# Starting the output projection's first operand splits at the end of the attention block, with recounted semaphores in the mixer-output stage

A Trainium2 kernel in raw Bass, reviewed for correctness before it was run.

## The reference

~~~python
import math
import jax
import jax.numpy as jnp
from jax import lax
import numpy as np
D_MODEL = 1024
BATCH = 1
SEQ = 1024
DEPTH = 2
CHUNK = 64
HEAD_DIM = 64
A_Q_HEADS = 8
A_KV_HEADS = 2
A_WINDOW = 128
A_WINDOW_CHUNKS = A_WINDOW // CHUNK
B_HEADS = 8
SB_BLOCK = 128
C_HEADS = 16
C_LEFT_CHUNKS = 8
C_REL_CLIP = 256
C_REL_SIZE = (CHUNK - 1) + C_REL_CLIP + 1
T5_BUCKETS = 32
T5_MAX_DIST = 128
N_GROUPS = 4
EXPERTS_PER_GROUP = 8
N_EXPERTS = N_GROUPS * EXPERTS_PER_GROUP
D_EXPERT = 512
MOE_TOP_K = 2
MOE_BLOCK = 128
DEEPNORM_ALPHA = (2 * DEPTH) ** 0.25
DEEPNORM_BETA = (8 * DEPTH) ** -0.25
LN_EPS = 1e-5
NEG_INF = -1e30
N_EVEN = (DEPTH + 1) // 2
N_ODD = DEPTH // 2
A_Q_W = A_Q_HEADS * HEAD_DIM
A_KV_W = A_KV_HEADS * HEAD_DIM
B_W = B_HEADS * HEAD_DIM
AB_SPLIT_SIZES = (A_Q_W, A_KV_W, A_KV_W, B_W, B_W, B_W)
AB_IN = sum(AB_SPLIT_SIZES)
AB_OUT = A_Q_W + B_W
C_W = C_HEADS * HEAD_DIM
kernel_name = "hybrid_swa_stickbreak_chunkattn_hmoe"
def layer_norm(x, g, b):
    xf = x.astype(jnp.float32)
    mu = jnp.mean(xf, axis=-1, keepdims=True)
    var = jnp.mean(jnp.square(xf - mu), axis=-1, keepdims=True)
    y = (xf - mu) * lax.rsqrt(var + LN_EPS) * g.astype(jnp.float32) + b.astype(jnp.float32)
    return y.astype(x.dtype)
def t5_bucket(rel):
    nb = T5_BUCKETS // 2
    max_exact = nb // 2
    ret = jnp.where(rel > 0, nb, 0)
    n = jnp.abs(rel)
    nf = jnp.maximum(n, 1).astype(jnp.float32)
    large = max_exact + (jnp.log(nf / max_exact) / math.log(T5_MAX_DIST / max_exact)
                         * (nb - max_exact)).astype(jnp.int32)
    large = jnp.minimum(large, nb - 1)
    return ret + jnp.where(n < max_exact, n, large)
def swa_sink_attention(q, k, v, sinks, t5_bias):
    b, s = q.shape[0], q.shape[1]
    nc = s // CHUNK
    grp = A_Q_HEADS // A_KV_HEADS
    band = A_WINDOW_CHUNKS * CHUNK
    qc = q.reshape(b, nc, CHUNK, A_KV_HEADS, grp, HEAD_DIM)
    def band_of(t):
        tc = t.reshape(b, nc, CHUNK, A_KV_HEADS, HEAD_DIM)
        parts = [jnp.pad(tc, ((0, 0), (n, 0), (0, 0), (0, 0), (0, 0)))[:, :nc]
                 for n in range(A_WINDOW_CHUNKS - 1, -1, -1)]
        return jnp.concatenate(parts, axis=2)
    kb, vb = band_of(k), band_of(v)
    scores = jnp.einsum('bcqkgd,bcskd->bckgqs', qc, kb).astype(jnp.float32) * HEAD_DIM ** -0.5
    qi = jnp.arange(CHUNK)
    kj = jnp.arange(band)
    rel = (kj[None, :] - (band - CHUNK)) - qi[:, None]
    bias = t5_bias[t5_bucket(rel)].astype(jnp.float32)
    bias = jnp.transpose(bias, (2, 0, 1)).reshape(A_KV_HEADS, grp, CHUNK, band)
    key_pos = jnp.arange(nc)[:, None] * CHUNK - (band - CHUNK) + kj[None, :]
    valid = (key_pos >= 0)[None, :, None, None, None, :]
    scores = jnp.where(valid, scores + bias, NEG_INF)
    sink = sinks.astype(jnp.float32).reshape(A_KV_HEADS, grp)[None, None, :, :, None, None]
    m = jnp.maximum(jnp.max(scores, axis=-1, keepdims=True), sink)
    p = jnp.exp(scores - m)
    probs = p / (jnp.sum(p, axis=-1, keepdims=True) + jnp.exp(sink - m))
    out = jnp.einsum('bckgqs,bcskd->bcqkgd', probs.astype(vb.dtype), vb)
    return out.reshape(b, s, A_Q_W)
def stick_breaking_attention(q, k, v):
    b, s = q.shape[0], q.shape[1]
    nblk = s // SB_BLOCK
    scale = HEAD_DIM ** -0.5
    qh = jnp.transpose(q, (0, 2, 1, 3)).astype(jnp.float32)
    kh = jnp.transpose(k, (0, 2, 1, 3)).astype(jnp.float32)
    vh = jnp.transpose(v, (0, 2, 1, 3))
    q_blocks = jnp.transpose(qh.reshape(b, B_HEADS, nblk, SB_BLOCK, HEAD_DIM), (2, 0, 1, 3, 4))
    key_pos = jnp.arange(s)
    def one_block(args):
        qb, i = args
        z = jnp.einsum('bhqd,bhsd->bhqs', qb, kh) * scale
        qpos = i * SB_BLOCK + jnp.arange(SB_BLOCK)
        causal = (key_pos[None, :] < qpos[:, None])[None, None]
        log_keep = jnp.where(causal, jax.nn.log_sigmoid(-z), 0.0)
        later = lax.cumsum(log_keep, axis=3, reverse=True) - log_keep
        w = jnp.where(causal, jnp.exp(jax.nn.log_sigmoid(z) + later), 0.0)
        return jnp.einsum('bhqs,bhsd->bhqd', w.astype(vh.dtype), vh)
    out = lax.map(one_block, (q_blocks, jnp.arange(nblk)))
    return jnp.transpose(out, (1, 0, 3, 2, 4)).reshape(b, s, B_W)
def chunk_band_attention(q, k, v, rel_table):
    b, s = q.shape[0], q.shape[1]
    nc = s // CHUNK
    left = C_LEFT_CHUNKS * CHUNK
    band = left + CHUNK
    kp = jnp.pad(k, ((0, 0), (left, 0), (0, 0), (0, 0)))
    vp = jnp.pad(v, ((0, 0), (left, 0), (0, 0), (0, 0)))
    qi = jnp.arange(CHUNK)
    kj = jnp.arange(band)
    dist = qi[:, None] + left - kj[None, :]
    idx = jnp.clip(dist, -(CHUNK - 1), C_REL_CLIP) + (CHUNK - 1)
    bias = rel_table[:, idx].astype(jnp.float32)
    scale = HEAD_DIM ** -0.5
    def one_chunk(c):
        start = c * CHUNK
        qc = lax.dynamic_slice_in_dim(q, start, CHUNK, axis=1)
        kc = lax.dynamic_slice_in_dim(kp, start, band, axis=1)
        vc = lax.dynamic_slice_in_dim(vp, start, band, axis=1)
        sc = jnp.einsum('bqhd,bshd->bhqs', qc, kc).astype(jnp.float32) * scale + bias
        valid = (start - left + kj) >= 0
        sc = jnp.where(valid[None, None, None, :], sc, NEG_INF)
        p = jax.nn.softmax(sc, axis=-1)
        return jnp.einsum('bhqs,bshd->bqhd', p.astype(vc.dtype), vc)
    out = lax.map(one_chunk, jnp.arange(nc))
    return jnp.transpose(out, (1, 0, 2, 3, 4)).reshape(b, s, C_W)
def ab_mixer(x, w_in, w_out, sinks, t5_bias):
    b, s, _ = x.shape
    proj = x @ w_in
    splits = list(np.cumsum(AB_SPLIT_SIZES)[:-1])
    qa, ka, va, qb, kb, vb = jnp.split(proj, splits, axis=-1)
    ya = swa_sink_attention(qa.reshape(b, s, A_Q_HEADS, HEAD_DIM),
                            ka.reshape(b, s, A_KV_HEADS, HEAD_DIM),
                            va.reshape(b, s, A_KV_HEADS, HEAD_DIM), sinks, t5_bias)
    yb = stick_breaking_attention(qb.reshape(b, s, B_HEADS, HEAD_DIM),
                                  kb.reshape(b, s, B_HEADS, HEAD_DIM),
                                  vb.reshape(b, s, B_HEADS, HEAD_DIM))
    return jnp.concatenate([ya, yb], axis=-1) @ w_out
def c_mixer(x, w_in, w_out, rel_table):
    b, s, _ = x.shape
    q, k, v = jnp.split(x @ w_in, 3, axis=-1)
    y = chunk_band_attention(q.reshape(b, s, C_HEADS, HEAD_DIM),
                             k.reshape(b, s, C_HEADS, HEAD_DIM),
                             v.reshape(b, s, C_HEADS, HEAD_DIM), rel_table)
    return y @ w_out
def hier_moe(x, w_group, b_group, w_router, b_router, w_gate, w_up, w_down):
    b, s, d = x.shape
    n = b * s
    xt = x.reshape(n, d)
    g_logits = (xt @ w_group).astype(jnp.float32) + b_group.astype(jnp.float32)
    g_prob = jax.nn.softmax(g_logits, axis=-1)
    g_sel = jnp.argmax(g_logits, axis=-1)
    g_gate = jnp.take_along_axis(g_prob, g_sel[:, None], axis=1)
    e_logits = jnp.einsum('nd,gde->nge', xt, w_router).astype(jnp.float32) + b_router.astype(jnp.float32)
    e_logits = jnp.take_along_axis(e_logits, g_sel[:, None, None], axis=1)[:, 0]
    top_val, top_idx = lax.top_k(e_logits, MOE_TOP_K)
    weights = g_gate * jax.nn.softmax(top_val, axis=-1)
    expert_ids = g_sel[:, None] * EXPERTS_PER_GROUP + top_idx
    n_pairs = n * MOE_TOP_K
    tok = jnp.repeat(jnp.arange(n, dtype=jnp.int32), MOE_TOP_K)
    eid = expert_ids.reshape(-1).astype(jnp.int32)
    wt = weights.reshape(-1)
    order = jnp.argsort(eid)
    se = eid[order]
    counts = jnp.bincount(eid, length=N_EXPERTS)
    padded = ((counts + MOE_BLOCK - 1) // MOE_BLOCK) * MOE_BLOCK
    starts = jnp.cumsum(counts) - counts
    pends = jnp.cumsum(padded)
    pstarts = pends - padded
    dest = pstarts[se] + (jnp.arange(n_pairs) - starts[se])
    n_rows = n_pairs + N_EXPERTS * MOE_BLOCK
    n_blocks = n_rows // MOE_BLOCK
    row_tok = jnp.full((n_rows,), n, dtype=jnp.int32).at[dest].set(tok[order])
    row_w = jnp.zeros((n_rows,), jnp.float32).at[dest].set(wt[order])
    block_e = jnp.minimum(jnp.searchsorted(pends, jnp.arange(n_blocks) * MOE_BLOCK, side='right'),
                          N_EXPERTS - 1)
    x_pad = jnp.concatenate([xt, jnp.zeros((1, d), xt.dtype)], axis=0)
    xr = x_pad[row_tok].reshape(n_blocks, MOE_BLOCK, d)
    def expert_block(args):
        xb, e = args
        h = jax.nn.silu(xb @ w_gate[e]) * (xb @ w_up[e])
        return h @ w_down[e]
    out = lax.map(expert_block, (xr, block_e)).reshape(n_rows, d)
    y = jax.ops.segment_sum(out * row_w[:, None], row_tok, num_segments=n + 1)[:n]
    return y.astype(x.dtype).reshape(b, s, d)
def setup_inputs(seed: int = 0) -> dict:
    key = jax.random.key(seed)
    ks = jax.random.split(key, 18)
    f32 = jnp.float32
    nrm = lambda k, shape, sc: jax.random.normal(k, shape, f32) * sc
    return {
        "x": nrm(ks[0], (BATCH, SEQ, D_MODEL), 1.0),
        "ab_w_in": nrm(ks[1], (N_EVEN, D_MODEL, AB_IN), D_MODEL ** -0.5),
        "ab_w_out": nrm(ks[2], (N_EVEN, AB_OUT, D_MODEL), AB_OUT ** -0.5 * DEEPNORM_BETA),
        "ab_sinks": nrm(ks[3], (N_EVEN, A_Q_HEADS), 0.5),
        "t5_bias": nrm(ks[4], (T5_BUCKETS, A_Q_HEADS), 0.5),
        "c_w_in": nrm(ks[5], (N_ODD, D_MODEL, 3 * C_W), D_MODEL ** -0.5),
        "c_w_out": nrm(ks[6], (N_ODD, C_W, D_MODEL), C_W ** -0.5 * DEEPNORM_BETA),
        "c_rel_bias": nrm(ks[7], (N_ODD, C_HEADS, C_REL_SIZE), 0.5),
        "ln_gain": 1.0 + nrm(ks[8], (DEPTH, 2, D_MODEL), 0.02),
        "ln_bias": nrm(ks[9], (DEPTH, 2, D_MODEL), 0.02),
        "moe_w_group": nrm(ks[10], (DEPTH, D_MODEL, N_GROUPS), D_MODEL ** -0.5),
        "moe_b_group": nrm(ks[11], (DEPTH, N_GROUPS), 0.01),
        "moe_w_router": nrm(ks[12], (DEPTH, N_GROUPS, D_MODEL, EXPERTS_PER_GROUP), D_MODEL ** -0.5),
        "moe_b_router": nrm(ks[13], (DEPTH, N_GROUPS, EXPERTS_PER_GROUP), 0.01),
        "moe_w_gate": nrm(ks[14], (DEPTH, N_EXPERTS, D_MODEL, D_EXPERT), D_MODEL ** -0.5),
        "moe_w_up": nrm(ks[15], (DEPTH, N_EXPERTS, D_MODEL, D_EXPERT), D_MODEL ** -0.5),
        "moe_w_down": nrm(ks[16], (DEPTH, N_EXPERTS, D_EXPERT, D_MODEL), D_EXPERT ** -0.5 * DEEPNORM_BETA),
    }
def reference(x, ab_w_in, ab_w_out, ab_sinks, t5_bias, c_w_in, c_w_out, c_rel_bias,
              ln_gain, ln_bias, moe_w_group, moe_b_group, moe_w_router, moe_b_router,
              moe_w_gate, moe_w_up, moe_w_down):
    for layer in range(DEPTH):
        j = layer // 2
        if layer % 2 == 0:
            mix = ab_mixer(x, ab_w_in[j], ab_w_out[j], ab_sinks[j], t5_bias)
        else:
            mix = c_mixer(x, c_w_in[j], c_w_out[j], c_rel_bias[j])
        x = layer_norm(DEEPNORM_ALPHA * x + mix, ln_gain[layer, 0], ln_bias[layer, 0])
        ffn = hier_moe(x, moe_w_group[layer], moe_b_group[layer], moe_w_router[layer],
                       moe_b_router[layer], moe_w_gate[layer], moe_w_up[layer], moe_w_down[layer])
        x = layer_norm(DEEPNORM_ALPHA * x + ffn, ln_gain[layer, 1], ln_bias[layer, 1])
    return x
_drawn_inputs = setup_inputs
def setup_inputs(seed=0):
    import zlib
    import numpy as np
    out = dict(_drawn_inputs(seed))
    spreads = {}
    factors = {'ab_sinks': 25.416,
     'c_rel_bias': 2.957,
     'moe_b_group': 17.033,
     'moe_b_router': 7.258,
     't5_bias': 2.956}
    for name, (base, spread) in spreads.items():
        noise = np.random.default_rng([zlib.crc32(name.encode()), seed]).standard_normal(out[name].shape)
        drawn = base * np.exp(spread * noise) if base else spread * noise
        out[name] = jnp.asarray(drawn.astype(out[name].dtype))
    for name, factor in factors.items():
        out[name] = (out[name] * factor).astype(out[name].dtype)
    return out
~~~

## The kernel before

This version passed the check below.

Parts that the change does not touch are left out, as marked.

~~~python
import math
from contextlib import ExitStack
import numpy as np
import concourse.bass as bass
import concourse.mybir as mybir
F32 = mybir.dt.float32
F32R = mybir.dt.float32r
BF16 = mybir.dt.bfloat16
I32 = mybir.dt.int32
ALU = mybir.AluOpType
ACT = mybir.ActivationFunctionType
AX = mybir.AxisListType
P = 128
SEQ = 1024
D = 1024
TILES = SEQ // P
CH = D // P
DH = 64
BANK = 512
CHUNK = 64
ALPHA = 4 ** 0.25
LN_EPS = 1e-5
NEG = -1e30
GROUPS, PER_GROUP = 4, 8
EXPERTS = GROUPS * PER_GROUP
FF = 512
FCH = FF // P
PAIRS = 2 * SEQ
EXTRA = PAIRS // P - 1
BLOCKS = EXPERTS + EXTRA
NO_ROW = 4 * PAIRS
LINE_A, LINE_C = 384, 768
SLOT_W = 4096
KB = 256
AT_X_HI, AT_X_LO, AT_ROWS, AT_WORK = 0, 32, 64, 96
AT_GATE = 185
AT_ROUTE, AT_CHOICE, AT_PICKS = 172.25, 201, 168.25
EARLY, MADE = 2, 1
FILL = (14, 4)
SUMMED = 2
ARENA_KB = 202.75
ROUTE_GROUPS = ((0, 1, 2), (3, 4, 5), (6,), (7,))
ENTRY = [2 * group[0] for group in ROUTE_GROUPS]
ENTRIES = 2 * TILES
Q, K, V = "q", "k", "v"
FIRST, EXTRAS = 1, 2
EXPS, MARKS = 1, 2
COUNTS, MARKED = 1, 2
WEIGHTS, PLAN = 1, 2
# ... lines 50 to 120 left out
FULL = [(1, 0)] * 4 + [(1, 1)] * 4
EACH = [(1, 0)] * TILES
OTHER = [(1, 0), (0, 0)] * (TILES // 2)
NONE = [(0, 0)] * TILES
LAYERS = (
# ... lines 126 to 145 left out
def build(nc, x, ab_w_in, ab_w_out, ab_sinks, t5_bias, c_w_in, c_w_out, c_rel_bias, ln_gain, ln_bias,
          moe_w_group, moe_b_group, moe_w_router, moe_b_router, moe_w_gate, moe_w_up, moe_w_down, out):
    ctx = ExitStack()
    with ctx:
        def sb(name, shape, dt=F32):
            return ctx.enter_context(nc.sbuf_tensor(name, shape, dt))
        x1_dram = nc.dram_tensor("x1_rows", [SEQ, D], F32).ap()
        x2_dram = nc.dram_tensor("x2_rows", [SEQ, D], F32).ap()
        o_dram = nc.dram_tensor("expert_rows", [PAIRS, D], F32).ap()
        w_dram = nc.dram_tensor("pair_weights", [PAIRS, 1], F32).ap()
        lines_a_dram = nc.dram_tensor("bias_lines_a", [8, LINE_A], F32)
        lines_c_dram = nc.dram_tensor("bias_lines_c", [16, LINE_C], F32)
# ... lines 158 to 161 left out
        psum = ctx.enter_context(nc.psum_tensor("psum", [P, 8 * BANK], F32))
# ... lines 163 to 198 left out
        def sems(*names):
            made = [nc.alloc_semaphore(n) for n in names]
            phase_sems.extend(made)
            return made
        def lasting_sems(*names):
            return [ctx.enter_context(nc.semaphore(n)) for n in names]
# ... lines 205 to 233 left out
        y_chunks = [place(AT_ROWS + 4 * n, SEQ) for n in range(CH)]
        def y_of(layer, n):
            return w_raw[0] if layer == 0 and n == CH - 1 else y_chunks[n]
        out_slots = [place(AT_WORK + 89 + 4 * i, D) for i in range(4)] + w_raw[1:3]
# ... lines 238 to 240 left out
        def fetch_out(sp, layer, c):
            if layer == 0 and c < 4:
                for h in range(2):
                    r0 = c * DH + 256 * h
                    sp.dma_start(out_slots[c][DH * h:DH * (h + 1), :], w_out_of[0][r0:r0 + DH, :]
                                 ).then_inc(out_in[c], 16)
            else:
                sp.dma_start(out_slots[c], w_out_of[layer][c * P:(c + 1) * P, :]).then_inc(out_in[c], 16)
        def transpose_group(pe, dst_bank, rows, c0, n, stride):
            for j in range(n):
                m = pe.transpose(dst_bank[:, j * P:(j + 1) * P], rows[:, c0 + j:rows.shape[1]:stride], ident[:])
            return m
        def split_hi(act, tile, src):
            return act.copy(tile, src)
        def split_lo(eng, tile, src, high):
            return eng.tensor_tensor(tile, src, high.bitcast(F32), ALU.subtract)
        def cols_of(a, half, t):
# ... lines 258 to 263 left out
        class Load:
            def __init__(self):
# ... lines 266 to 287 left out
                def gpsimd(pool):
# ... lines 289 to 297 left out
                    for group, f0 in zip(ROUTE_GROUPS, ENTRY):
                        for c in range(2):
                            f, n = f0 + c * len(group), len(group)
                            k.link(pool.iota(pair_id[:, f:f + n], pattern=[[2 * P, n]], base=2 * P * group[0] + c + 1,
                                             channel_multiplier=2, allow_small_or_imprecise_dtypes=True))
# ... lines 303 to 307 left out
                def scalar(act, split_w, keep_half, first_split):
                    def keep_tile(t):
                        for g in (2 * t, 2 * t + 1):
                            act.wait_ge(turned, g + 1)
                            split_hi(act, cols_of(x_hi, g % 2, g // 2), by_chunk(g % 4)).then_inc(hi_kept, 1)
                    with nc.allow_non_contiguous_dma(reason="32 x 8 table, once"):
                        act.dma_start(t5_tab[0:8, :], t5_bias.rearrange("b h -> h b")).then_inc(tab_in, 16)
# ... lines 315 to 331 left out
                def vector(dve, split_w, keep_half):
                    def keep_tile(t):
                        for g in (2 * t, 2 * t + 1):
                            dve.wait_ge(hi_kept, g + 1)
                            split_lo(dve, cols_of(x_lo, g % 2, g // 2), by_chunk(g % 4),
                                     cols_of(x_hi, g % 2, g // 2)).then_inc(lo_kept, 1)
                    dve.wait_ge(tab_in, 32)
                    edges = [m for m in range(384) if m == 0 or t5_bucket(m - 255) != t5_bucket(m - 256)] + [384]
# ... lines 340 to 370 left out
                    pe.wait_ge(ident_ready, 2)
                    for t in range(5):
                        turn_tile(t)
                    first_halves(0)
                    turn_tile(5)
                    first_halves(1)
                    turn_tile(6)
                    first_halves(2)
                    turn_tile(7)
                    pe.wait_ge(lo_kept, 2 * TILES)
                self.half_ready = lambda pe: pe.wait_ge(lo_kept, TILES)
                self.sync, self.gpsimd, self.scalar, self.vector, self.tensor = sync, gpsimd, scalar, vector, tensor
        def attention(layer, lead):
            plan = LAYERS[layer]
            n_a = sum(pair.kind == "a" for pair in plan.pairs)
            n_soft = sum(pair.soft for pair in plan.pairs)
            has_b = n_soft < len(plan.pairs)
            soft_steps = n_soft * TILES
            width, ahead = (256, 1) if n_a else (640, 0)
            WK = AT_WORK
            w_hi = first_w_hi + [place(WK + 32, CH * P, F32R)]
            w_lo = first_w_lo + [place(WK + 40, CH * P, F32R)]
            def w_slot(i):
                return i if i < plan.first else i % 2
            pen = Pen(WK + 12)
# ... lines 396 to 417 left out
                biased = [pen(width) for _ in range(2)]
                probs_a = [[pen(width) for _ in range(2)] for _ in range(2)]
                probs_t = [[pen(width) for _ in range(2)] for _ in range(2)]
                assert pen.kb <= WK + 89
            low = [[small[:, 2 * par + h:2 * par + h + 1] for h in range(2)] for par in range(2)]
            rowsum = [[small[:, 4 + 2 * par + h:5 + 2 * par + h] for h in range(2)] for par in range(2)]
            recip = [[small[:, 8 + 2 * par + h:9 + 2 * par + h] for h in range(2)] for par in range(2)]
            less_sinks = small[:, 16:24]
            last_values = [small[:, 24 + TILES * b:24 + TILES * (b + 1)] for b in range(2)]
            (hi_ready, lo_ready, proj_done, hi_kept, proj_kept, o_ready, y_kept, bias_ready, dve_seq, pool_seq,
             consts_ready, s_ready0, s_ready1, s_read0, s_read1, low_ready0, low_ready1, e_ready0, e_ready1,
             p_ready0, p_ready1, t_ready0, t_ready1, t_copied0, t_copied1, bias_in0,
             bias_in1) = sems(*[f"{s}_{layer}" for s in (
                 "hi_ready", "lo_ready", "proj_done", "hi_kept", "proj_kept", "o_ready", "y_kept", "bias_ready",
                 "dve_seq", "pool_seq", "consts_ready", "s_ready0", "s_ready1", "s_read0", "s_read1", "low_ready0",
                 "low_ready1", "e_ready0", "e_ready1", "p_ready0", "p_ready1",
                 "t_ready0", "t_ready1", "t_copied0", "t_copied1", "bias_in0", "bias_in1")])
            s_ready, s_read = (s_ready0, s_ready1), (s_read0, s_read1)
            low_ready, e_ready = (low_ready0, low_ready1), (e_ready0, e_ready1)
            p_ready = (p_ready0, p_ready1)
            t_ready, t_copied = (t_ready0, t_ready1), (t_copied0, t_copied1)
            bias_in = (bias_in0, bias_in1)
            B_TURN, B_PROJ, B_OUT = 4, 6, 7
            def need(eng, sem, n):
                if n > 0:
                    eng.wait_ge(sem, n)
            def probs_of(s, h):
                pair, t = plan.at(s)
                if pair.soft:
# ... lines 447 to 466 left out
            def _(sp):
# ... lines 468 to 479 left out
                fetch_bias(0)
                for n in range(len(plan.pairs)):
                    for at, i in enumerate(plan.fills[n]):
                        need(sp, lo_ready, (i if plan.slot[i - 1] == plan.slot[i] else 1) - lead.early)
                        fetch_job(sp, layer, i)
                        if at == 0 and n + 1 < n_soft:
                            fetch_bias(n + 1)
                sp.wait_ge(proj_done, 2 * len(plan.jobs))
                for c in range(4):
                    fetch_out(sp, layer, c)
            @block.tensor
            def _(pe):
                def project(i, g, part):
                    steps = ((w_hi[w_slot(i)], x_hi), (w_hi[w_slot(i)], x_lo), (w_lo[w_slot(i)], x_hi))
                    for a in range(12 * part, 12 * part + 12):
                        k, c = a // CH, a % CH
# ... lines 496 to 501 left out
                        if k == 2 and c == 0:
                            need(pe, lo_ready, i + 1 - lead.early)
                        w, xs = steps[k]
                        mm = pe.matmul(job_bank(i, g), w[:, c * P:(c + 1) * P], xs[:, c, half_cols(g)],
                                       start=(a == 0), stop=(a == 23))
                    if part == 1:
                        mm.then_inc(proj_done, 1)
                def scores(s):
                    pair, t = plan.at(s)
# ... lines 511 to 524 left out
                    for h in range(2):
                        done[h].then_inc(s_ready[h], 1)
                def turn(s, h, what):
                    pair, t = plan.at(s)
# ... lines 529 to 595 left out
            def free_for(eng, i):
                job = plan.jobs[i]
                n = job.pair.n
                if job.m == Q:
                    for h in range(2):
                        need(eng, s_ready[h], TILES * (n - 1))
                elif job.m == K and plan.before(n) is not None:
                    for h in range(2):
                        eng.wait_ge(s_ready[h], TILES * (plan.before(n) + 1))
            @block.scalar
            def _(act):
                def split_w(i):
                    act.wait_ge(raw_in[plan.slot[i]], raw_before[layer][plan.slot[i]] + plan.landed[i])
                    if i >= plan.first:
                        act.wait_ge(proj_done, plan.nth[i - 2, 1] + 1)
                    act.copy(w_hi[w_slot(i)], raw_of(layer, i)).then_inc(hi_ready, 1)
                def keep_half(i, g):
                    job = plan.jobs[i]
                    b, kv = job.pair.n % 2, job.pair.kv
                    cols = half_cols(g)
                    if job.m != V:
                        act.wait_ge(proj_done, plan.nth[i, g] + 1)
                        free_for(act, i)
                    if job.m == Q:
                        act.mul(q_hi[b][:, cols], job_bank(i, g), DH ** -0.5).then_inc(hi_kept, 1)
                    elif job.m == K:
                        act.copy(k_hi[kv][:, cols], job_bank(i, g)).then_inc(hi_kept, 1)
                    if g == 1 and i != plan.first - 1 and plan.first <= i + 2 < len(plan.jobs):
                        split_w(i + 2)
                def keep_values(s, h):
# ... lines 626 to 639 left out
                def sigmoid(s, h):
                    pair, t = plan.at(s)
                    act.wait_ge(s_ready[h], s + 1)
                    if s == soft_steps:
                        act.wait_ge(lines_c_out, 16)
# ... lines 645 to 659 left out
                split_w(plan.first + 1)
                for s in range(plan.steps):
                    pair, t = plan.at(s)
                    if s + 1 < plan.steps:
                        begin(s + 1)
                    for i, g in plan.halves_ended(s, 0):
                        keep_half(i, g)
                    for h in range(2):
                        keep_turned(act, act.copy, s, h, "low")
                    if "values" in plan.group[s]:
                        for h in range(2):
                            keep_values(s, h)
                    if high(pair, t) and not pair.soft:
                        for h in range(2):
                            keep_turned(act, act.copy, s, h, "high")
                    for i, g in plan.halves_ended(s, 1):
                        keep_half(i, g)
            @block.vector
            def _(dve):
                chain = Chain(dve, dve_seq)
                def split_w(i):
                    dve.wait_ge(hi_ready, i + 1 - lead.early)
                    split_lo(dve, w_lo[w_slot(i)], raw_of(layer, i), w_hi[w_slot(i)]).then_inc(lo_ready, 1)
                def keep_half(i, g):
                    job = plan.jobs[i]
                    b, kv = job.pair.n % 2, job.pair.kv
                    cols = half_cols(g)
                    if job.m == V:
                        dve.wait_ge(proj_done, plan.nth[i, g] + 1)
                    else:
                        dve.wait_ge(hi_kept, plan.nth_split[i, g] + 1)
# ... lines 691 to 694 left out
                    elif job.m == K:
                        split_lo(dve, k_lo[kv][:, cols], job_bank(i, g), k_hi[kv][:, cols]).then_inc(proj_kept, 1)
                    else:
                        old = [n for m, n in plan.index if m == V and n < job.pair.n]
# ... lines 699 to 703 left out
                        else:
                            value_steps(job.pair, job_bank(i, g), g)
                    if g == 1 and i != plan.first - 1 and plan.first <= i + 2 < len(plan.jobs):
                        split_w(i + 2)
                def value_steps(pair, values, g):
# ... lines 709 to 715 left out
                def lower(s, h):
                    pair, t = plan.at(s)
                    nk = pair.blocks[t] * P
                    dve.wait_ge(s_ready[h], s + 1)
                    need(dve, e_ready[h], s)
                    if t == 0:
# ... lines 722 to 755 left out
                def keep_y(s):
                    pair, t = plan.at(s)
                    dve.wait_ge(o_ready, s + 1)
                    y = y_of(layer, pair.n)
                    if pair.soft:
                        dve.tensor_copy(y[:, half_cols(t // 4)], bank(B_OUT)).then_inc(y_kept, 1)
                    else:
                        for i in range(4):
                            a = t - 3 + i
                            ins = dve.tensor_scalar(y[:, a * P:(a + 1) * P], bank(B_OUT)[:, i * P:(i + 1) * P],
                                                    last_values[b_of(pair)][:, a:a + 1], None, ALU.add)
                        ins.then_inc(y_kept, 1)
                def begin(s):
                    for h in range(2):
# ... lines 770 to 782 left out
                split_w(plan.first + 1)
                for s in range(plan.steps):
                    pair, t = plan.at(s)
                    if s + 1 < plan.steps:
                        begin(s + 1)
                    for i, g in plan.halves_ended(s, 0):
                        keep_half(i, g)
                    if s + 1 < plan.steps and plan.at(s + 1)[0].soft:
                        scale(s + 1)
                    if high(pair, t) and pair.soft:
                        for h in range(2):
                            keep_turned(dve, dve.tensor_copy, s, h, "high")
                    for i, g in plan.halves_ended(s, 1):
                        keep_half(i, g)
                    if s > 0 and s % 4 == 0:
                        keep_y(s - 1)
                keep_y(plan.steps - 1)
            @block.gpsimd
            def _(pool):
                lead.gpsimd(pool)
                chain = Chain(pool, pool_seq)
                for n in range(n_soft):
                    pool.wait_ge(bias_in[n % 2], 32 * (n // 2 + 1))
                    first = CHUNK if n_a else 0
                    for h in range(2):
                        if first:
                            pool.memset(bias[n % 2][h][0:CHUNK, width - first:width], NEG)
                        pool.memset(bias[n % 2][h][0:CHUNK, 0:CHUNK], NEG)
                        ins = pool.memset(bias[n % 2][h][CHUNK:P, width - first - CHUNK:width], NEG)
# ... lines 812 to 833 left out
            dve.tensor_scalar(st[:, 17:18], st[:, 12:13], st[:, 16:17], -1.0, ALU.mult, ALU.mult
                              ).then_inc(scale_ready, 1)
        def norm_apply(act, rows, t, nth, scale_ready, normed):
            st = stats[:, t % 4, :]
            act.wait_ge(scale_ready, nth + 1)
            act.activation(rows, rows, ACT.Identity, bias=st[:, 17:18], scale=st[:, 16:17]).then_inc(normed, 1)
        def norm_gain(eng, rows, gain, t, normed, gained):
            eng.wait_ge(normed, t + 1)
            eng.tensor_tensor(rows, rows, gain, ALU.mult).then_inc(gained, 1)
        def norm_shift(pool, rows, shift, t, gained, shifted):
            pool.wait_ge(gained, t + 1)
            pool.tensor_tensor(rows, rows, shift, ALU.add).then_inc(shifted, 1)
        AT_W_HI, AT_W_LO = AT_WORK + 12, AT_WORK + 44
        class MixerOut:
            def __init__(self, layer, moe):
                self.layer, self.moe = layer, moe
                n = f"_m{layer}"
                w_hi = place(AT_W_HI, CH * D, F32R).rearrange("p (c n) -> p c n", c=CH)
                w_lo = place(AT_W_LO, CH * D, F32R).rearrange("p (c n) -> p c n", c=CH)
                x_t = place(AT_WORK, D)
                gain_bias = place(AT_WORK + 4, 2 * D).rearrange("p (k n) -> p k n", k=2)
                (x_in, par_in, gain_in, yh_kept, yl_kept, wh_ready, wl_ready, mix_ready, added, var_ready, root_ready,
                 normed, x_turned, x_kept, x1_first, x1_out, log_ready, log_kept, chain_sem, chosen_sent, rank_ready, ones_sent,
                 list_done, lists_ready, sent, exp_done, counted, weighed,
                 route_scaled) = sems(
                     *[s + n for s in (
                         "x_in", "par_in", "gain_in", "yh_kept", "yl_kept", "wh_ready", "wl_ready", "mix_ready", "added",
                         "var_ready", "root_ready", "normed", "x_turned", "x_kept", "x1_first", "x1_out", "log_ready",
                         "log_kept", "chain", "chosen_sent", "rank_ready", "ones_sent", "list_done", "lists_ready",
# ... lines 863 to 866 left out
                N_PAR = 9
                T, G, E = TILES, GROUPS, EXPERTS
                most = 2 * max(len(group) for group in ROUTE_GROUPS)
                pen = Pen(AT_ROUTE)
                gmax, gkey, m1, m2, gap, gate, near = [pen(T) for _ in range(7)]
# ... lines 872 to 900 left out
                B_TURN, B_LOG, B_LIST, B_COUNT, B_EXTRA = 4, 6, 7, 3, 3
                def rank_bank(g):
                    return bank(B_LIST if g == 0 else g - 1)
                def sync(sp):
# ... lines 905 to 912 left out
                    sp.dma_start(b_route[:, 0:G],
                                 moe_b_group[layer:layer + 1, :].to_broadcast([P, G])).then_inc(par_in, 16)
                    sp.dma_start(b_route[:, G:],
                                 moe_b_router[layer:layer + 1].rearrange("o g e -> o (g e)").to_broadcast([P, E])
                                 ).then_inc(par_in, 16)
                    for cols, src in ((gain_cols, ln_gain), (bias_cols, ln_bias)):
                        sp.dma_start(cols, src[layer, 0:1, :].rearrange("o (p c) -> (o p) c", c=CH)
                                     ).then_inc(par_in, 16)
                    for c in (6, 7):
                        sp.wait_ge(wl_ready, c - 5)
                        fetch_out(sp, layer, c)
                    for t in range(T):
                        sp.wait_ge(yl_kept, t + 1)
                        sp.dma_start(rows_all[:, t, :], x_src[t * P:(t + 1) * P, :]).then_inc(x_in, 16)
                    sp.wait_ge(wl_ready, 6)
                    for k, src in enumerate((ln_gain, ln_bias)):
                        sp.dma_start(gain_bias[:, k, :], src[layer, 0:1, :].to_broadcast([P, D])
                                     ).then_inc(gain_in, 16)
                    sp.wait_ge(wl_ready, CH)
                    moe.fetch(sp, 0, 0)
                    for t in range(T):
                        if t == T - 1:
                            sp.wait_ge(mix_ready, T)
                            moe.fetch(sp, 0, 1)
                            moe.fetch(sp, 0, 2)
# ... lines 938 to 943 left out
                def tensor(pe):
# ... lines 945 to 973 left out
                    def lists(g):
                        for i in range(2 * len(ROUTE_GROUPS[g])):
                            f = ENTRY[g] + i
                            pe.wait_ge(ones_sent, f + 1)
# ... lines 978 to 980 left out
                    def product(t, half, c, k, **more):
                        ys, w = ((x_hi, w_hi), (x_lo, w_hi), (x_hi, w_lo))[k]
                        return pe.matmul(bank(2 * (t % 2) + half), ys[:, c, t * P:(t + 1) * P],
                                         w[:, c, half * BANK:(half + 1) * BANK],
                                         start=(k == 0 and c == 0), stop=(k == 2 and c == CH - 1), **more)
                    def quarter(t, q):
                        half = q // 2
                        for a in range(12 * (q % 2), 12 * (q % 2) + 12):
                            mm = product(t, half, a % CH, a // CH)
                        return mm
                    def first_products(c, k, t):
                        for half in range(2):
                            mm = product(t, half, c, k, skip_group_check=True)
                        if k == 2 and c == CH - 1:
                            mm.then_inc(mix_ready, 1)
                    for c in range(CH - 1):
                        for k in range(3):
                            if k == 0:
                                pe.wait_ge(yh_kept, c + 1)
                                pe.wait_ge(wh_ready, c + 1)
                            if k == 1:
                                pe.wait_ge(yl_kept, c + 1)
                            if k == 2:
                                pe.wait_ge(wl_ready, c + 1)
                            for t in range(2):
                                first_products(c, k, t)
                    pe.wait_ge(yl_kept, CH)
                    pe.wait_ge(wl_ready, CH)
                    for t in range(2):
                        for k in range(3):
                            first_products(CH - 1, k, t)
                    for t in range(2, T):
                        pe.wait_ge(added, t - 1)
                        quarter(t, 0)
                        if t == 2:
                            sum_route()
                        router(0 if t == 2 else t - 1)
                        if t == T - 1:
                            ranks(1)
# ... lines 1020 to 1040 left out
                    ranks(3)
                    pe.wait_ge(chosen_sent, len(ROUTE_GROUPS) + 1)
                    pe.matmul(bank(B_COUNT)[:, 0:E], ones_bf[:], so_far[:, T, :], start=True, stop=True
                              ).then_inc(counted, 1)
                    keep_at_work(pe, 0, 3)
                    lists(3)
                    keep_at_work(pe, 0, 10)
                    pe.wait_ge(lists_ready, FIRST)
                def list_extras(pe):
                    for f in range(ENTRIES):
                        pe.wait_ge(sent, MARKS)
                        mm = pe.matmul(bank(B_EXTRA)[:, 0:EXTRA], at_slot_x[:, f, :], at_block_x[:, f, :],
                                       start=(f == 0), stop=(f == ENTRIES - 1))
                    mm.then_inc(counted, 1)
                def scalar(act, split_gate):
                    for c in range(CH):
                        split_hi(act, x_hi[:, c, :], y_of(layer, c)).then_inc(yh_kept, 1)
                        act.wait_ge(out_in[c], out_landed[layer][c])
                        split_hi(act, w_hi[:, c, :], out_slots[c]).then_inc(wh_ready, 1)
                    def keep_turned(t):
                        if t >= 1:
                            act.wait_ge(log_ready, t + 1)
                        for half in range(2):
                            act.wait_ge(x_turned, 2 * t + half + 1)
                            act.copy(x_t[:, half * BANK:(half + 1) * BANK], bank(B_TURN + half)).then_inc(x_kept, 1)
                    for t in range(T - 1):
                        norm_root(act, t, var_ready, root_ready)
                        keep_turned(t)
                    act.wait_ge(mix_ready, T)
                    split_gate(0)
                    keep_turned(T - 1)
                    norm_root(act, T - 1, var_ready, root_ready)
                    split_gate(1)
                def exponentials(act):
                    act.wait_ge(sent, EXPS)
                    act.activation(gexp, gexp, ACT.Exp)
                    act.activation(gap, gap, ACT.Exp).then_inc(exp_done, 1)
                dve_links = [0]
                def vector(dve):
                    chain = Chain(dve, chain_sem)
                    L = chain.link
                    for c in range(CH):
                        dve.wait_ge(yh_kept, c + 1)
                        split_lo(dve, x_lo[:, c, :], y_of(layer, c), x_hi[:, c, :]).then_inc(yl_kept, 1)
                        dve.wait_ge(wh_ready, c + 1)
                        split_lo(dve, w_lo[:, c, :], out_slots[c], w_hi[:, c, :]).then_inc(wl_ready, 1)
                    def add(t):
                        rows = rows_all[:, t, :]
                        dve.wait_ge(mix_ready, t + 1)
                        if t == 0:
                            dve.wait_ge(x_in, 16 * T)
                        dve.scalar_tensor_tensor(out=rows, in0=rows, scalar=ALPHA, in1=bank(2 * (t % 2), 2),
                                                 op0=ALU.mult, op1=ALU.add).then_inc(added, 1)
                    def begin_norm(t):
                        dve.wait_ge(added, t + 1)
                        norm_begin(dve, rows_all[:, t, :], t, chain, var_ready)
                        if t == 0:
# ... lines 1098 to 1139 left out
                    def choose(g, parts=(0, 1)):
                        group = ROUTE_GROUPS[g]
                        t0, nt, f0 = group[0], len(group), ENTRY[g]
                        ts = slice(t0, t0 + nt)
                        lg = logits[:, ts, 0:G]
# ... lines 1145 to 1249 left out
                    L(dve.tensor_copy(count_row, bank(B_COUNT)[:, 0:E]))
                    dve.wait_ge(list_done, len(ROUTE_GROUPS))
                    L(dve.tensor_scalar(empty, bank(B_LIST)[:, 0:E], 0.0, float(NO_ROW), ALU.is_equal, ALU.mult))
                    L(dve.scalar_tensor_tensor(out=listed, in0=bank(B_LIST)[:, 0:E], scalar=-1.0, in1=empty,
# ... lines 1254 to 1261 left out
                def pair_weights(dve):
                    chain = Chain(dve, chain_sem, dve_links[0])
                    L = chain.link
# ... lines 1265 to 1272 left out
                def plan_extras(dve):
                    chain = Chain(dve, chain_sem, dve_links[0])
                    L = chain.link
# ... lines 1276 to 1289 left out
                def mark_extras(dve):
                    chain = Chain(dve, chain_sem, dve_links[0])
                    L = chain.link
# ... lines 1293 to 1312 left out
                def keep_extras(dve):
                    chain = Chain(dve, chain_sem, dve_links[0])
                    L = chain.link
# ... lines 1316 to 1333 left out
        class Moe:
            def __init__(self, layer):
                self.layer = layer
                self.n = f"_e{layer}"
                self.raw_in = [[nc.alloc_semaphore(f"raw{w}{side}{self.n}") for side in "lr"] for w in range(3)]
# ... lines 1339 to 1343 left out
                self.sems = [nc.alloc_semaphore(s + self.n) for s in names]
                self.extra_sems = [nc.alloc_semaphore(s + self.n) for s in extra_names]
# ... lines 1346 to 1363 left out
            def run(self, before, combine):
# ... lines 1365 to 1375 left out
                ALL_DOWN = 1 + EXPERTS + 1
                hi_ready, lo_ready, used = (hi0, hi1, hi2), (lo0, lo1, lo2), (gate_done, up_done, down_done)
                rows_in, y_out = (rows_in0, rows_in1), (y_out0, y_out1)
                GATE, UP, DOWN = 0, 1, 2
                B_GATE, B_UP, B_XT, B_HT, B_Y = (0, 1), 2, 3, 5, 6
# ... lines 1381 to 1396 left out
                LAST = EXPERTS - 1
                picks, tail = combine.picks, (combine.tail_hi, combine.tail_lo)
                HALF = SLOT_W // 2
# ... lines 1400 to 1668 left out
                def _(act):
                    def split_half(w, e, s):
                        act.wait_ge(self.raw_in[w][s], 1 + 16 * (e + 1))
                        cols = slice(s * HALF, (s + 1) * HALF)
                        act.copy(w_hi[w][:, cols], self.raw[w][:, cols]).then_inc(hi_ready[w], 1)
                    def split(w, e):
                        act.wait_ge(used[w], 1 + e)
# ... lines 1676 to 1727 left out
                    def more(j):
                        for w in range(3):
                            if w == 0:
                                act.wait_ge(x_raw, 1 + 96 * (j + 1))
                                act.wait_ge(x_down, 1 + j)
                            act.copy(w_hi[w], self.x_raw[w]).then_inc(x_hi_w, 1)
                        act.wait_ge(x_turn, 1 + j + 1)
                        act.copy(c_hi[0], bank(B_XT, 2)).then_inc(x_colh, 1)
# ... lines 1736 to 1751 left out
                def _(dve):
# ... lines 1753 to 1760 left out
                    def keep_cols(e, b):
                        dve.wait_ge(xh_kept, 1 + e + 1)
                        split_lo(dve, c_lo[b], bank(B_XT, 2), c_hi[b]).then_inc(xl_kept, 1)
                    chain, count = Chain(dve, picked), []
                    before.vector(dve)
# ... lines 1766 to 1774 left out
                    def step(e, i, b, last):
# ... lines 1776 to 1786 left out
                        dve.wait_ge(hh_kept, 1 + e + 1)
                        split_lo(dve, h_lo, bank(B_HT), h_hi).then_inc(hl_kept, 1)
                        if not last:
                            split_half(UP, e + 1, 1)
# ... lines 1791 to 1841 left out
                    def more(j):
# ... lines 1843 to 1846 left out
                        dve.wait_ge(x_colh, 1 + j + 1)
                        split_lo(dve, c_lo[0], bank(B_XT, 2), c_hi[0]).then_inc(x_cols, 1)
                        dve.wait_ge(x_act, 1 + j + 1)
                        dve.tensor_tensor(hid, act_g, bank(B_UP), ALU.mult).then_inc(x_h, 1)
                        dve.wait_ge(x_hth, 1 + j + 1)
                        split_lo(dve, h_lo, bank(B_HT), h_hi).then_inc(x_htl, 1)
                        dve.wait_ge(x_down, 1 + j + 1)
                        dve.tensor_copy(rows[0], bank(B_Y, 2)).then_inc(x_y, 1)
# ... lines 1855 to 1863 left out
        class Combine:
# ... lines 1865 to 1905 left out
            def split_early_hi(self, act, i):
                if not self.last:
                    act.wait_ge(raw_in[i], raw_before[1][i] + LAYERS[1].landed[i])
                    split_hi(act, first_w_hi[i], first_raw[i]).then_inc(early_hi, 1)
            def split_early(self, dve, i):
                if not self.last:
# ... lines 1912 to 1976 left out
            def begin(self):
# ... lines 1978 to 2051 left out
                def scalar(act, split_w=None, keep_half=None, first_split=None):
                    def keep_tile(t):
# ... lines 2054 to 2056 left out
                        for g in (2 * t, 2 * t + 1):
                            act.wait_ge(turned, g + 1)
                            split_hi(act, cols_of(x_hi, g % 2, g // 2), by_chunk(g % 2)).then_inc(hi_kept, 1)
                    self.scale_rows(act, 2)
                    for t in range(TILES):
# ... lines 2062 to 2078 left out
                def vector(dve, split_w=None, keep_half=None):
                    chain = Chain(dve, chain_sem)
                    def keep_tile(t):
                        for g in (2 * t, 2 * t + 1):
                            dve.wait_ge(hi_kept, g + 1)
                            split_lo(dve, cols_of(x_lo, g % 2, g // 2), by_chunk(g % 2),
                                     cols_of(x_hi, g % 2, g // 2)).then_inc(lo_kept, 1)
                    self.split_early(dve, 1)
                    for t in range(TILES):
# ... lines 2088 to 2167 left out
_INS = ["x", "ab_w_in", "ab_w_out", "ab_sinks", "t5_bias", "c_w_in", "c_w_out", "c_rel_bias", "ln_gain", "ln_bias",
        "moe_w_group", "moe_b_group", "moe_w_router", "moe_b_router", "moe_w_gate", "moe_w_up", "moe_w_down"]
def kernel(**inputs):
# ... lines 2171 to 2174 left out
    for name in _INS:
        a = np.ascontiguousarray(inputs[name])
        arrays[f"in_{name}"] = a
        args.append(nc.dram_tensor(f"in_{name}", a.shape, mybir.dt.from_np(a.dtype), kind="ExternalInput").ap())
    out = nc.dram_tensor("out_rows", (1, SEQ, D), F32, kind="ExternalOutput").ap()
# ... lines 2180 to 2183 left out
~~~

## The change

The mixer-output stage needs every attention output chunk and every output-weight chunk split into a high and a low fp32r part for its matmuls. The change moves the first of these splits into the tail of the attention block: y chunks 0 and 1 (high), y chunk 0 (low) and weight chunk 0 (high). ScalarE and VectorE do them while the last attention steps drain. The tensor engine can then begin the first products right after the block boundary, and the counts of `yh_kept`, `yl_kept` and `wh_ready` are shifted to match.

~~~diff
--- before.py
+++ after.py
@@ -379,8 +379,11 @@
                     turn_tile(7)
                     pe.wait_ge(lo_kept, 2 * TILES)
                 self.half_ready = lambda pe: pe.wait_ge(lo_kept, TILES)
                 self.sync, self.gpsimd, self.scalar, self.vector, self.tensor = sync, gpsimd, scalar, vector, tensor
+        AT_W_HI, AT_W_LO = AT_WORK + 12, AT_WORK + 44
+        Y_EARLY = 2
+        out_hi = place(AT_W_HI, CH * D, F32R).rearrange("p (c n) -> p c n", c=CH)
         def attention(layer, lead):
             plan = LAYERS[layer]
             n_a = sum(pair.kind == "a" for pair in plan.pairs)
             n_soft = sum(pair.soft for pair in plan.pairs)
@@ -426,13 +429,13 @@
             last_values = [small[:, 24 + TILES * b:24 + TILES * (b + 1)] for b in range(2)]
             (hi_ready, lo_ready, proj_done, hi_kept, proj_kept, o_ready, y_kept, bias_ready, dve_seq, pool_seq,
              consts_ready, s_ready0, s_ready1, s_read0, s_read1, low_ready0, low_ready1, e_ready0, e_ready1,
              p_ready0, p_ready1, t_ready0, t_ready1, t_copied0, t_copied1, bias_in0,
-             bias_in1) = sems(*[f"{s}_{layer}" for s in (
+             bias_in1, y_hi) = sems(*[f"{s}_{layer}" for s in (
                  "hi_ready", "lo_ready", "proj_done", "hi_kept", "proj_kept", "o_ready", "y_kept", "bias_ready",
                  "dve_seq", "pool_seq", "consts_ready", "s_ready0", "s_ready1", "s_read0", "s_read1", "low_ready0",
                  "low_ready1", "e_ready0", "e_ready1", "p_ready0", "p_ready1",
-                 "t_ready0", "t_ready1", "t_copied0", "t_copied1", "bias_in0", "bias_in1")])
+                 "t_ready0", "t_ready1", "t_copied0", "t_copied1", "bias_in0", "bias_in1", "y_hi")])
             s_ready, s_read = (s_ready0, s_ready1), (s_read0, s_read1)
             low_ready, e_ready = (low_ready0, low_ready1), (e_ready0, e_ready1)
             p_ready = (p_ready0, p_ready1)
             t_ready, t_copied = (t_ready0, t_ready1), (t_copied0, t_copied1)
@@ -673,8 +676,17 @@
                         for h in range(2):
                             keep_turned(act, act.copy, s, h, "high")
                     for i, g in plan.halves_ended(s, 1):
                         keep_half(i, g)
+                act.wait_ge(proj_done, 2 * len(plan.jobs))
+                for c in range(Y_EARLY):
+                    act.wait_ge(y_kept, 2 * (c + 1))
+                    split_hi(act, x_hi[:, c, :], y_of(layer, c)).then_inc(y_hi, 1)
+                    if c == 0:
+                        for h in range(2):
+                            act.wait_ge(s_ready[h], plan.steps - TILES)
+                        act.wait_ge(out_in[0], out_landed[layer][0])
+                        split_hi(act, out_hi[:, 0, :], out_slots[0])
             @block.vector
             def _(dve):
                 chain = Chain(dve, dve_seq)
                 def split_w(i):
@@ -795,8 +807,10 @@
                     for i, g in plan.halves_ended(s, 1):
                         keep_half(i, g)
                     if s > 0 and s % 4 == 0:
                         keep_y(s - 1)
+                dve.wait_ge(y_hi, 1)
+                split_lo(dve, x_lo[:, 0, :], y_of(layer, 0), x_hi[:, 0, :])
                 keep_y(plan.steps - 1)
             @block.gpsimd
             def _(pool):
                 lead.gpsimd(pool)
@@ -842,9 +856,8 @@
             eng.tensor_tensor(rows, rows, gain, ALU.mult).then_inc(gained, 1)
         def norm_shift(pool, rows, shift, t, gained, shifted):
             pool.wait_ge(gained, t + 1)
             pool.tensor_tensor(rows, rows, shift, ALU.add).then_inc(shifted, 1)
-        AT_W_HI, AT_W_LO = AT_WORK + 12, AT_WORK + 44
         class MixerOut:
             def __init__(self, layer, moe):
                 self.layer, self.moe = layer, moe
                 n = f"_m{layer}"
@@ -921,9 +934,10 @@
                     for c in (6, 7):
                         sp.wait_ge(wl_ready, c - 5)
                         fetch_out(sp, layer, c)
                     for t in range(T):
-                        sp.wait_ge(yl_kept, t + 1)
+                        if t > 0:
+                            sp.wait_ge(yl_kept, t)
                         sp.dma_start(rows_all[:, t, :], x_src[t * P:(t + 1) * P, :]).then_inc(x_in, 16)
                     sp.wait_ge(wl_ready, 6)
                     for k, src in enumerate((ln_gain, ln_bias)):
                         sp.dma_start(gain_bias[:, k, :], src[layer, 0:1, :].to_broadcast([P, D])
@@ -994,18 +1008,19 @@
                         if k == 2 and c == CH - 1:
                             mm.then_inc(mix_ready, 1)
                     for c in range(CH - 1):
                         for k in range(3):
-                            if k == 0:
-                                pe.wait_ge(yh_kept, c + 1)
-                                pe.wait_ge(wh_ready, c + 1)
-                            if k == 1:
-                                pe.wait_ge(yl_kept, c + 1)
+                            if k == 0 and c >= Y_EARLY:
+                                pe.wait_ge(yh_kept, c + 1 - Y_EARLY)
+                            if k == 0 and c > 0:
+                                pe.wait_ge(wh_ready, c)
+                            if k == 1 and c > 0:
+                                pe.wait_ge(yl_kept, c)
                             if k == 2:
                                 pe.wait_ge(wl_ready, c + 1)
                             for t in range(2):
                                 first_products(c, k, t)
-                    pe.wait_ge(yl_kept, CH)
+                    pe.wait_ge(yl_kept, CH - 1)
                     pe.wait_ge(wl_ready, CH)
                     for t in range(2):
                         for k in range(3):
                             first_products(CH - 1, k, t)
@@ -1053,11 +1068,13 @@
                                        start=(f == 0), stop=(f == ENTRIES - 1))
                     mm.then_inc(counted, 1)
                 def scalar(act, split_gate):
                     for c in range(CH):
-                        split_hi(act, x_hi[:, c, :], y_of(layer, c)).then_inc(yh_kept, 1)
-                        act.wait_ge(out_in[c], out_landed[layer][c])
-                        split_hi(act, w_hi[:, c, :], out_slots[c]).then_inc(wh_ready, 1)
+                        if c >= Y_EARLY:
+                            split_hi(act, x_hi[:, c, :], y_of(layer, c)).then_inc(yh_kept, 1)
+                        if c > 0:
+                            act.wait_ge(out_in[c], out_landed[layer][c])
+                            split_hi(act, w_hi[:, c, :], out_slots[c]).then_inc(wh_ready, 1)
                     def keep_turned(t):
                         if t >= 1:
                             act.wait_ge(log_ready, t + 1)
                         for half in range(2):
@@ -1079,11 +1096,13 @@
                 def vector(dve):
                     chain = Chain(dve, chain_sem)
                     L = chain.link
                     for c in range(CH):
-                        dve.wait_ge(yh_kept, c + 1)
-                        split_lo(dve, x_lo[:, c, :], y_of(layer, c), x_hi[:, c, :]).then_inc(yl_kept, 1)
-                        dve.wait_ge(wh_ready, c + 1)
+                        if c >= Y_EARLY:
+                            dve.wait_ge(yh_kept, c + 1 - Y_EARLY)
+                        if c > 0:
+                            split_lo(dve, x_lo[:, c, :], y_of(layer, c), x_hi[:, c, :]).then_inc(yl_kept, 1)
+                            dve.wait_ge(wh_ready, c)
                         split_lo(dve, w_lo[:, c, :], out_slots[c], w_hi[:, c, :]).then_inc(wl_ready, 1)
                     def add(t):
                         rows = rows_all[:, t, :]
                         dve.wait_ge(mix_ready, t + 1)
~~~

## The check

The check is the build for the chip, then a run in the instruction-level simulator with its race detector on. The run must end, and the outputs must be finite and agree with the reference within bounds. The ways it can end:

A. it passes
B. a data race: two accesses to the same memory (SBUF, PSUM or DRAM) that nothing orders, a PSUM bank conflict among them
C. a semaphore race: a wait that different increments can meet, or an increment or clear that is not ordered with a wait and can change what the wait sees
D. deadlock or hang: instructions wait on each other for ever, whether the build finds the cycle, the simulator stops, or the run times out
E. NaN or inf turns up in an output or on the way
F. wrong values: finite, but they differ from the reference by more than the check allows
G. a read of memory that was never written or still holds another tile's data, or an access out of bounds
H. the build refuses the kernel: no space, an operand or instruction that the hardware rules do not allow, or a check of the builder such as low-precision accumulation
I. the chip stops the program with an error

## The review, before the run

The main risk is memory that attention still uses when the early splits overwrite it.

**`x_hi[:, 0:2, :]`, written early by ScalarE.** The readers are the projections on PE. `act.wait_ge(proj_done, 2 * len(plan.jobs))` stands before the writes. `project` increments `proj_done` once per (job, half), on the last matmul of part 1, so the full count means no projection is left. VectorE's earlier reads of `x_hi`, made for `x_lo`, precede the projections through `lo_kept`. Safe.

**`x_lo[:, 0, :]`, written by VectorE.** It follows `dve.wait_ge(y_hi, 1)`. ScalarE makes that increment after its own `proj_done` wait, so PE's reads of `x_lo` are ordered transitively. The same wait covers the read of `x_hi[:, 0, :]`. It also covers VectorE's re-read of y chunk 0, because ScalarE waited on `y_kept` first.

**y chunks.** `keep_y` runs at s = 4, 8, …, 60 and once after the loop: 16 increments for 64 steps, two per pair. Chunk c belongs to pair n = c, so `2 * (c + 1)` gives 2 and 4, the right counts.

**`out_hi[:, 0, :]`, the place that deserves least trust.** It covers `AT_WORK + 12` to `+ 16` KB, and attention's `Pen(WK + 12)` hands out memory from the same start. The allocation order is not shown. The guard `act.wait_ge(s_ready[h], plan.steps - TILES)` waits for 56 of 64 steps on both heads, so the scores of pairs 0 to 6 are done. That is exactly right for `q_hi[0]`, a 4 KB tile indexed by `pair.n % 2` and last used by pair 6. Pair 7 uses `q_hi[1]`, 4 KB further if the two are consecutive. VectorE's read of `q_hi[0]` for the low part comes before those scores. The guard would be too weak if `k_hi[0]` lay there and pair 7 used it. The form of the guard points to q. The attention weight slot at `WK + 32` is clear of it.

**`out_slots[0]`.** ScalarE waits for `out_landed[layer][0]` on `out_in[0]`. The fetch follows the sync engine's full `proj_done` wait, so it does not depend on the new tail. Later VectorE reads the slot for `w_lo` after the block boundary. The refill for c = 6 waits for `wl_ready` 1, which VectorE's c = 0 split still raises.

**Increments absent from two splits.** The `out_hi` copy is followed on ScalarE by the chunk-1 copy with `y_hi`. The `x_lo` split is followed by the last `keep_y`. The consumers are in the next block. The old code already relied on that boundary, since it read y chunks there with no `y_kept` wait.

**Recounted semaphores.**
- `yh_kept`: six increments, c = 2..7. PE and VectorE wait for `c + 1 - 2`, which is 1 at c = 2.
- `wh_ready`: seven increments, c = 1..7. The waits are for c.
- `yl_kept`: seven increments. PE waits for c, and for `CH - 1` before the last chunk.
- `wl_ready`: still eight, so the waits for 1, 2, 6 and `CH` hold.
- Row loads: `rows_all[:, t, :]` waits for `yl_kept` t, so y chunk t has been consumed. Chunk 0 was consumed in attention, so dropping its wait is sound.

A forgotten old-count wait in the omitted lines could hang the run, but every visible user is updated.

**Deadlock.** VectorE's new wait stands after its loop. ScalarE's tail needs only `y_kept` 4, finished scores, finished projections and a DMA. None of these needs the final `keep_y`, so there is no cycle.

**PSUM.** The new tail touches no bank. PE's earlier start writes banks 0 to 3 only after the block boundary.

**Build and numerics.** `AT_W_HI`, `Y_EARLY` and `out_hi` are defined before both users, and shapes and fp32r views match the old ones. One more phase semaphore per attention has to fit among the 256 that the Trainium skill's overview page gives for the core, of which some are reserved. The arithmetic is unchanged.

Chances: A 0.82, B 0.08, C 0.02, D 0.03, E 0.005, F 0.02, G 0.01, H 0.01, I 0.005.

Forecast: A

## The result

The version read memory that it had not written, or went out of bounds.

~~~text
RuntimeError: Attempt to read data for sbuf tensor arena_126_5425 (id: 146) accessed memory that's potentially conflicting with
  - arena_28_76 (line 185, 
~~~

## The repair

A later version passed the same check. Against the failing version:

~~~diff
--- before.py
+++ after.py
@@ -855,19 +855,19 @@
             eng.wait_ge(normed, t + 1)
             eng.tensor_tensor(rows, rows, gain, ALU.mult).then_inc(gained, 1)
         def norm_shift(pool, rows, shift, t, gained, shifted):
             pool.wait_ge(gained, t + 1)
             pool.tensor_tensor(rows, rows, shift, ALU.add).then_inc(shifted, 1)
         class MixerOut:
             def __init__(self, layer, moe):
                 self.layer, self.moe = layer, moe
                 n = f"_m{layer}"
-                w_hi = place(AT_W_HI, CH * D, F32R).rearrange("p (c n) -> p c n", c=CH)
+                w_hi = out_hi
                 w_lo = place(AT_W_LO, CH * D, F32R).rearrange("p (c n) -> p c n", c=CH)
                 x_t = place(AT_WORK, D)
                 gain_bias = place(AT_WORK + 4, 2 * D).rearrange("p (k n) -> p k n", k=2)
                 (x_in, par_in, gain_in, yh_kept, yl_kept, wh_ready, wl_ready, mix_ready, added, var_ready, root_ready,
                  normed, x_turned, x_kept, x1_first, x1_out, log_ready, log_kept, chain_sem, chosen_sent, rank_ready, ones_sent,
                  list_done, lists_ready, sent, exp_done, counted, weighed,
                  route_scaled) = sems(
                      *[s + n for s in (
                          "x_in", "par_in", "gain_in", "yh_kept", "yl_kept", "wh_ready", "wl_ready", "mix_ready", "added",
~~~

## Why

The fault is that chunk 0 of one region is written through one tensor and read through another. The change allocates `out_hi = place(AT_W_HI, CH * D, F32R).rearrange("p (c n) -> p c n", c=CH)` ahead of `attention`. `MixerOut.__init__` keeps its own allocation of the same bytes: `w_hi = place(AT_W_HI, CH * D, F32R).rearrange("p (c n) -> p c n", c=CH)`. Offset, length, dtype and view agree, but each `MixerOut` calls `place` again, so its `w_hi` is a separate tensor from `out_hi`.

In the earlier version every chunk of `w_hi` was written and read through one tensor. The ScalarE loop in `MixerOut` ran `split_hi(act, w_hi[:, c, :], out_slots[c])` for all c from 0 to 7.

The change puts that line under `if c > 0:`, so chunk 0 is never written through `w_hi`. Its only writer is now `split_hi(act, out_hi[:, 0, :], out_slots[0])` at the tail of attention, which leaves those bytes owned by the `out_hi` tensor.

Two readers of chunk 0 still go through `w_hi`:

- VectorE runs `split_lo(dve, w_lo[:, c, :], out_slots[c], w_hi[:, c, :])` at c = 0, with no wait before it.
- PE runs `product` for c = 0, k = 0 and k = 1 through `ys, w = ((x_hi, w_hi), (x_lo, w_hi), (x_hi, w_lo))[k]`, also with no wait in that loop.

The simulator refuses reads such as these of bytes that still belong to an earlier tensor. The message fits this: a read through `arena_126_5425` met memory that belongs to the lower-numbered `arena_28_76`. By the numbering in the names, the reader would be `MixerOut`'s `w_hi` and the holder would be `out_hi`.

The other operands of the early splits do not have this problem in the lines printed. `out_slots` and `y_chunks` are each built once at the level of `build`. Attention and `MixerOut` use the same names `x_hi` and `x_lo`.

The repair is one line, `w_hi = out_hi`. It removes the second tensor, so chunk 0 is written and read through one owner. Chunks 1 to 7 are then also written through `out_hi`, by the unchanged ScalarE loop. Nothing else in the repair differs. The repaired version passed with every wait and count of the change as it was, so the recounted semaphores, the new place of the splits in the order and the guard on `s_ready` are not what the check refused. The moved weight split matters here because it writes through `out_hi`.

The repair moves no byte and adds no order. The data read through `w_hi` would have been the data written through `out_hi`. It therefore corrects the naming that the checker goes by and does not change what the program computes. It is a proper correction all the same, since the two names always meant one buffer.

The message is cut off, so it does not show the reading instruction. Whether PE or VectorE met the refusal first is not settled. The reported line 185 falls in the left-out lines 163 to 198 if it counts this file, and may be inside `place`. That `arena_28_76` is `out_hi` itself is inferred from the repair and the numbering, and is not printed.

## On a chip

Probably only the checker objects. Both tensors come from `place(AT_W_HI, CH * D, F32R)`, and the Trainium skill's SBUF page says an operand is encoded as a start address with step and count pairs, so a chip would read the bytes that ScalarE wrote. The repaired version, with the same addresses and waits, passed in the simulator; no run of either version on a chip is shown.

## The review in hindsight

The review picked the right buffer, `out_hi[:, 0, :]`, as the place of least trust, but for another reason: whether attention still used those bytes. It closed the handover to the next stage with "shapes and fp32r views match the old ones" and "The consumers are in the next block". Both statements are true, but neither asks through which tensor the consumers read.

The printed code answers that. `MixerOut` still has its own `w_hi = place(AT_W_HI, ...)`, and the change leaves that line alone, moving the constants `AT_W_HI, AT_W_LO` from above the class. The new `if c > 0:` leaves chunk 0 of `w_hi` with no writer, while `product` and the `split_lo` at c = 0 still read it. Listing a writer and a reader for each handle, and not only for each address, would have shown a read with no write through that tensor. The review gave G a chance of 0.01.

Its counts of `yh_kept`, `wh_ready` and `yl_kept`, its ordering through `proj_done` and its case against a deadlock hold: the repaired version passed with all of them unchanged.

## What to carry to other kernels

When a write is moved to an earlier stage, check that its reader uses the same tensor object, and not a second allocation at the same offset. For each handle and each chunk, name a write that goes through that handle. A loop trip newly skipped by a condition such as `if c > 0` is a place where one can go missing. Matching address, shape and dtype does not satisfy a simulator that tracks which tensor owns the bytes.
